# A change to a kernel

A Trainium2 kernel in raw Bass. Each change is traced through the code before it is run; then its result is given, and at the end why.

## The inputs

From the reference program:

~~~python
D_MODEL = 1024
BATCH = 1
SEQ = 256
DEPTH = 2
N_MIXERS = 3
N_HEADS = 8
HEAD_DIM = D_MODEL // N_HEADS
ROT_DIM = HEAD_DIM // 4
ROPE_THETA = 500000.0
MOBA_BLOCK = 256
MOBA_TOPK = 3
Q_CHUNK = 16
POOL_WINDOWS = (2, 4, 8, 16)
N_POOL_GROUPS = len(POOL_WINDOWS)
POOL_GROUP_DIM = D_MODEL // N_POOL_GROUPS
CONV_WIDTH = 3
D_FF = 4 * D_MODEL
NORM_EPS = 1e-6
NEG_INF = -1e30
CHUNK = 64
N_A_LAYERS = DEPTH // 2
N_B_LAYERS = DEPTH - N_A_LAYERS
MLA_HEADS = 8
Q_LORA = 384
KV_LORA = 256
NOPE_DIM = 128
ROPE_DIM = 64
V_DIM = 128
ROPE_THETA_2 = 10000.0
Q_BLOCK = 128
B_HEADS = 16
B_HEAD_DIM = 64
LEFT_CHUNKS = 8
BAND = (LEFT_CHUNKS + 1) * CHUNK
MAX_REL = 256
REL_TABLE = MAX_REL + CHUNK
D_FF_2 = -(-8 * D_MODEL // (3 * 256)) * 256
EPS = 1e-6
_drawn_inputs = setup_inputs
def setup_inputs(seed=0):
    out = dict(first_inputs(seed))
    for name, value in second_inputs(seed + 1).items():
        if name != "x":
            out[name + "_2"] = value
    return out
def setup_inputs(seed=0):
    import zlib
    import numpy as np
    out = dict(_drawn_inputs(seed))
    spreads = {}
    factors = {'norm_mix': 4.478, 'mla_g_q_2': 4.225, 'b_rel_table_2': 3.767}
    for name, (base, spread) in spreads.items():
        noise = np.random.default_rng([zlib.crc32(name.encode()), seed]).standard_normal(out[name].shape)
        drawn = base * np.exp(spread * noise) if base else spread * noise
        out[name] = __import__('jax').numpy.asarray(drawn.astype(out[name].dtype))
    for name, factor in factors.items():
        out[name] = (out[name] * factor).astype(out[name].dtype)
    return out
~~~

## The kernel

This version passes the check below. Parts that the changes do not touch are left out, as marked.

~~~python
from contextlib import ExitStack
import concourse.bass as bass
from concourse import mybir
F32 = mybir.dt.float32
F32R = mybir.dt.float32r
I32 = mybir.dt.int32
ALU = mybir.AluOpType
ACT = mybir.ActivationFunctionType
P = 128
T = 256
TT = T // P
D = 1024
# ... lines 13 to 16 left out
SLOTS = 4
# ... lines 18 to 40 left out
def plan():
    def add(kind, n, width=W):
        first = len(CHUNKS)
        CHUNKS.extend((kind, i, width) for i in range(n))
        return first
    def mlp(layer):
        first = len(CHUNKS)
# ... lines 48 to 54 left out
        first = len(CHUNKS)
# ... lines 56 to 79 left out
AT = plan()
# ... lines 81 to 83 left out
def place():
    ffn = {AT["ffn0"] + m for m in range(2, 3 * NF)} | {AT["ffn1"] + m for m in range(2, 3 * NF)}
    slot, prev, nth = [], [], []
    last = [-SLOTS + s for s in range(SLOTS)]
# ... lines 88 to 93 left out
        last[s] = c
# ... lines 95 to 106 left out
def two_blocks(nc, a, out):
    with ExitStack() as ctx:
# ... lines 109 to 168 left out
        ps = ctx.enter_context(nc.psum_tensor("ps", [P, 8 * HALF], F32))
        def bank(b, lo=0, hi=HALF):
# ... lines 171 to 174 left out
        w_used = sem("w_used")
# ... lines 176 to 191 left out
        x_ready = sem("x_ready")
# ... lines 193 to 199 left out
        acc_part = sem("acc_part")
# ... lines 201 to 225 left out
        v_copied = sem("v_copied")
        kT_copied = sem("kT_copied")
        vs_copied = sem("vs_copied")
# ... lines 229 to 252 left out
        mlp = [Ffn("mlp0", AT["mlp0"]), Ffn("mlp1", AT["mlp1"])]
        ffn = [Ffn("ffn0", AT["ffn0"]), Ffn("ffn1", AT["ffn1"])]
        moba = Attn("moba", 8, 128.0 ** -0.5, 0)
        mla = Attn("mla", 8, 192.0 ** -0.5, 16)
        chk = Attn("chk", 16, 1.0, 32)
        mla.by_row = q_scale
        XR = {"mix0": 0, "mlp0": 1, "mix1": 2, "mlp1": 3, "final": 4, "pre0": 5, "fpre0": 6,
              "kvsrc": 7, "pre1": 7, "fpre1": 8}
        TURN = {"mix0": 0, "mlp0": 1, "mlp1": 2, "pre0": 3, "lora": 4, "fpre0": 5, "kvsrc": 6,
                "pre1": 7, "fpre1": 8}
        XSR = {"mix0": 0, "mlp0": 1, "mix1": 2, "mlp1": 3, "pre0": 4, "lora": 5, "fpre0": 6,
               "kvsrc": 7, "pre1": 8, "fpre1": 9}
        ACTN = {"mix0": 0, "mlp0": 1, "mix1": 2, "mlp1": 3, "pre0": 4, "lora": 5, "fpre0": 6,
                "kvsrc": 7, "pre1": 8, "fpre1": 9}
        ACC = {"wo": 0, "mlp0": 1, "mlp1": 2, "mwo": 3, "ffn0": 4, "bwo": 5, "ffn1": 6}
# ... lines 268 to 274 stand in the diff
        POSTS = {"post0": "fpre0", "fpost0": "kvsrc", "post1": "fpre1"}
        GATE, UP = 6, 4
        def turned_bank(name, p):
            return 4 + (p % 2 if name in SPLIT_ENTRY else p)
        def quarter(name, p):
            h, t = (p % 2, p // 2) if name in BY_TILES else (p // 2, p % 2)
            return h, t, slice(h * HALF, (h + 1) * HALF)
        def act_quarter(acts, name, p):
            h, t, _ = quarter(name, p)
            return acts[:, 4 * h:4 * h + 4, t * P:(t + 1) * P]
# ... lines 285 to 294 left out
        LORA_PARTS = ((0, 0, 3), (1, 0, 3), (0, 3, 6), (1, 3, 6))
# ... lines 296 to 306 left out
        def source(kind, i):
# ... lines 308 to 313 left out
            if kind == "wa":
# ... lines 315 to 348 left out
        def row(name, lo=0, hi=D):
# ... lines 350 to 356 left out
        def _(sp):
# ... lines 358 to 416 left out
            for t in range(TT):
                for h in range(2):
                    sp.wait_ge(x_ready, 4 * 9 + 2 * t + h + 1)
# ... lines 420 to 422 left out
        BOTH = "both token tiles"
        def norm_stat(name, t, what, lo=0, hi=1):
# ... lines 425 to 432 left out
        def _(pool):
# ... lines 434 to 471 left out
            wait_row(pool, "kvsrc")
# ... lines 473 to 485 left out
        def split_stats(act, sum_squares, root, name, done, acc):
            for t in range(TT):
                for h in range(2):
                    p = 2 * t + h
                    act.wait_ge(*((acc_part, 3 * acc + p + 1) if p < 3 else (w_used, done)))
# ... lines 491 to 495 left out
        def post_stats(act, sum_squares, root, name, done, acc):
            act.wait_ge(acc_part, 3 * acc + 2)
# ... lines 498 to 515 left out
        def _(act):
# ... lines 517 to 527 left out
            def hi_before(c):
                while cursor[0] < NCH and PREV[cursor[0]] < c:
                    hi_next()
# ... lines 531 to 554 left out
            def root(name, t, width=1):
                count = 2 if t is BOTH else 1
                act.wait_ge(var_ready, 2 * NORM[name] + (2 if t is BOTH else t + 1))
                nc.scalar.activation(norm_stat(name, t, 2, 0, width), norm_stat(name, t, 1, 0, width),
                                     ACT.Sqrt).then_inc(root_ready, count)
            def stats(name, rooted=True):
                for t in range(TT):
                    act.wait_ge(x_ready, x_done(name, t))
# ... lines 563 to 567 left out
            def copy_turned(name, parts=range(4)):
                for p in parts:
                    act.wait_ge(turned, 4 * TURN[name] + p + 1)
                    nc.scalar.activation(act_quarter(act_hi, name, p),
                                         bank(turned_bank(name, p)).rearrange("p (k t) -> p k t", t=P),
                                         ACT.Copy).then_inc(act_hi_ready, 1)
# ... lines 574 to 715 left out
            def copy_qkv(i):
                n = QKV_ORDER[i]
                hi_before(2 * i + 1)
# ... lines 719 to 727 left out
            hi_before(10)
# ... lines 729 to 732 left out
            attention(moba, AT["wo"], last_values)
            hi_before(AT["wo"] + 2)
            copy_turned("mlp0")
            stats("mlp0")
            mlp_layer(mlp[0], 0)
            hi_before(mlp[0].first + 31)
            for t in range(TT):
                for h in range(2):
                    p = 2 * t + h
                    act.wait_ge(x_ready, 4 * XR["mix1"] + p + 1)
                    if t:
                        act.wait_ge(squares, squares_before("mix1") + p - 1)
                    sum_squares("mix1", t, x[:, t, h * HALF:(h + 1) * HALF], HALF, h)
                root("mix1", t)
                if t == 0:
                    act.wait_ge(scale_ready, 4)
                    nc.scalar.activation(band[:, :, 0:T], const_band[:, :, 0:T], ACT.Copy,
                                         scale=norm_stat("mix1", 0, 6)).then_inc(band_first, 1)
# ... lines 751 to 753 left out
            hi_before(AT["pool"])
            copy_turned("mlp1")
            stats("mlp1")
            mlp_layer(mlp[1], 1)
            hi_before(mlp[1].first + 31)
            copy_turned("pre0", (0, 1))
# ... lines 760 to 765 stand in the diff
                sum_squares("pre0", t, x[:, t, :], D)
# ... lines 767 to 772 stand in the diff
                sum_squares("lora", t, lora_acc(t, 0, QL), QL, 0)
                sum_squares("lora", t, lora_acc(t, QL, QL + KVL), KVL, 1)
            def copy_lora(p):
                t, k0, k1 = LORA_PARTS[p]
                act.wait_ge(turned, 4 * TURN["lora"] + p + 1)
                n = min(k1, 5) - k0
                b = LORA_BANKS[p]
                nc.scalar.activation(act_hi[:, k0:k0 + n, t * P:(t + 1) * P],
# ... lines 781 to 794 left out
                    nc.scalar.activation(kT[:, 4 * j + 2 * b:4 * j + 2 * b + 2, :].rearrange("p h t -> p (h t)"),
                                         bank((2, 0)[j] + b), ACT.Copy).then_inc(kn_copied, 1)
            def copy_values(j):
                act.wait_ge(w_used, AT["ukv"] + j + 1)
# ... lines 799 to 824 stand in the diff
                    copy_keys(1)
                if h == 3:
                    copy_values(1)
            attention(mla, AT["mwo"], last_heads)
            hi_before(AT["mwo"] + 2)
            split_stats(act, sum_squares, root, "post0", AT["mwo"] + 4, ACC["mwo"])
            ffn_layer(ffn[0], "fpre0", "post0")
            hi_before(ffn[0].first + 32)
            split_stats(act, sum_squares, root, "fpost0", ffn[0].first + 33, ACC["ffn0"])
# ... lines 834 to 837 left out
            copy_turned("kvsrc", (0,))
            root("fpost0", 1)
            copy_turned("kvsrc", (1,))
            hi_before(AT["kvk"])
            copy_turned("kvsrc", (2, 3))
            copy_keys_rest(0)
            hi_before(AT["kvk"] + 1)
            stats("kvsrc", rooted=False)
            copy_keys_rest(1)
            root("kvsrc", BOTH)
            preload(ACT.Exp)
            hi_before(AT["kvk"] + 2)
            copy_keys_rest(2)
            hi_before(AT["kvk"] + 3)
            copy_keys_rest(3)
            act.wait_ge(diagonal_ready, 2 * SPREAD["kvsrc"] + 2)
# ... lines 854 to 863 stand in the diff
            pair_step(chk, 1)
            for j in range(2, KT + 1):
                pair_step(chk, j)
                if j < KT - 2:
                    hi_half()
            split_stats(act, sum_squares, root, "post1", AT["bwo"] + 4, ACC["bwo"])
            ffn_layer(ffn[1], "fpre1", "post1")
            post_stats(act, sum_squares, root, "fpost1", ffn[1].first + 33, ACC["ffn1"])
        @block.vector
        def _(dve):
# ... lines 874 to 883 left out
            def lo_before(c):
                while cursor[0] < NCH and PREV[cursor[0]] < c:
                    lo_next()
# ... lines 887 to 898 left out
            def lo_next():
                if half_done[0]:
                    lo_half()
                    return
                q = cursor[0]
                lo_part(SLOT[q], CHUNKS[q][2], q + 1)
                cursor[0] += 1
            def mean_square(name, t, widths=(D,), before=None):
                dve.wait_ge(squares, squares_after(name, 1 if t is BOTH else t))
                for tile in (range(TT) if t is BOTH and before else (t,)):
                    for i, w in enumerate(widths):
                        ins = nc.vector.tensor_scalar(norm_stat(name, tile, 1, i, i + 1),
                                                      norm_stat(name, tile, 0, i, i + 1),
                                                      norm_stat(before, tile, 4) if before else 1.0 / w, EPS,
                                                      ALU.mult, ALU.add)
                ins.then_inc(var_ready, 2 if t is BOTH else 1)
            def inverse_root(name, t, widths=(D,), mean=True, before=None):
# ... lines 916 to 920 left out
                dve.wait_ge(root_ready, 2 * NORM[name] + (2 if t is BOTH else t + 1))
# ... lines 922 to 936 left out
            def norm(name):
# ... lines 938 to 962 left out
            def gained(name, p):
# ... lines 964 to 967 left out
                dve.wait_ge(x_ready, 4 * XR[level] + p + 1 if name in BY_QUARTERS + BY_TILES else x_done(name, t))
# ... lines 969 to 976 left out
            def split_turned(name, parts=range(4)):
                for p in parts:
                    dve.wait_ge(act_hi_ready, 4 * ACTN[name] + p + 1)
                    nc.vector.tensor_tensor(act_quarter(act_lo, name, p),
                                            bank(turned_bank(name, p)).rearrange("p (k t) -> p k t", t=P),
                                            act_quarter(act_hi, name, p).bitcast(F32), ALU.subtract)\
                        .then_inc(act_lo_ready, 1)
# ... lines 984 to 1048 left out
            def update_x(name, t):
# ... lines 1050 to 1055 left out
                for h in range(2):
                    cols = slice(h * HALF, (h + 1) * HALF)
                    nc.vector.scalar_tensor_tensor(out=x[:, t, cols], in0=y_gained[:, t, cols],
                                                   scalar=norm_stat(name, t, 6), in1=x[:, t, cols],
                                                   op0=ALU.mult, op1=ALU.add).then_inc(x_ready, 1)
                if t == TT - 1:
                    dve.sem_inc(row_used, 2)
            def post(name, before=None, then=None):
                wait_row(dve, name)
                for t in range(TT):
# ... lines 1066 to 1068 left out
                    for h in range(2):
                        cols = slice(h * HALF, (h + 1) * HALF)
                        nc.vector.scalar_tensor_tensor(out=x[:, t, cols], in0=xs[:, t, cols],
                                                       scalar=norm_stat(name, t, 6), in1=x[:, t, cols],
                                                       op0=ALU.mult, op1=ALU.add).then_inc(x_ready, 1)
# ... lines 1074 to 1076 left out
            def sum_entry(name, waits):
                def add(p):
                    h, t, cols = quarter(name, p)
                    dve.wait_ge(*waits[p])
                    nc.vector.tensor_tensor(x[:, t, cols], x[:, t, cols], bank(2 * t + h), ALU.add)\
                        .then_inc(x_ready, 1)
# ... lines 1083 to 1153 left out
            def mlp_layer(f, between=None):
                n0, last = f.first, f is mlp[1]
# ... lines 1156 to 1238 left out
            dve.sem_inc(x_ready, 4)
# ... lines 1240 to 1311 left out
            def pool_entry():
                def st(t, k, lo=0, hi=1):
                    return norm_stat("mix1", t, k, lo, hi)
                def add(p):
                    t, h = p // 2, p % 2
                    cols = slice(h * HALF, (h + 1) * HALF)
                    dve.wait_ge(*((acc_part, 3 * ACC["mlp0"] + p + 1) if p < 3 else (w_used, mlp[0].first + 32)))
                    nc.vector.scalar_tensor_tensor(out=x[:, t, cols], in0=bank(p), scalar=norm_stat("mlp0", t, 4),
                                                   in1=x[:, t, cols], op0=ALU.mult, op1=ALU.add).then_inc(x_ready, 1)
# ... lines 1321 to 1328 left out
                def newton(t):
                    dve.wait_ge(root_ready, 2 * NORM["mix1"] + t + 1)
# ... lines 1331 to 1336 left out
                gained("mix1", 0)
                add(1)
                gained("mix1", 1)
# ... lines 1340 to 1343 left out
                gained("mix1", 2)
                variance(1)
                gained("mix1", 3)
# ... lines 1347 to 1350 left out
            mlp_layer(mlp[0], scale_pool_weights)
            pool_entry()
            lo_before(mlp[0].first + 29)
            for b in range(4):
                dve.wait_ge(act_hi_ready, 4 * ACTN["mix1"] + b + 1)
                nc.vector.tensor_tensor(act_lo[:, 2 * b:2 * b + 2, :], by_token(bank(4 + b)),
                                        act_hi[:, 2 * b:2 * b + 2, :].bitcast(F32), ALU.subtract).then_inc(act_lo_ready, 1)
            lo_before(mlp[0].first + 31)
            sum_entry("mlp1", [(pool_part, p + 1) for p in range(3)] + [(w_used, AT["pool"] + 1)])
            late_roots("mlp1", square=True)
            def both_gains():
                wait_row(dve, "final")
                wait_row(dve, "pre0")
                link(nc.vector.tensor_tensor(row("pre0"), row("pre0"), row("final"), ALU.mult))
            mlp_layer(mlp[1], both_gains)
            for p in range(4):
                h, t, cols = quarter("pre0", p)
                dve.wait_ge(*((acc_part, 3 * ACC["mlp1"] + p + 1) if p < 3 else (w_used, mlp[1].first + 32)))
# ... lines 1369 to 1386 stand in the diff
            link(nc.vector.tensor_scalar(norm_stat("final", BOTH, 4), norm_stat("final", BOTH, 4), 1.0 / D, None,
                                         ALU.mult))
# ... lines 1389 to 1395 stand in the diff
            def rope_keys(t):
                k0 = QL + KVL
                tmp = [junk[:, D - (q + 1) * ROT2:D - q * ROT2] for q in range(4)]
                rope((lora_acc(t, k0, k0 + ROT2), lora_acc(t, k0 + ROT2, k0 + 2 * ROT2)),
                     (xs[:, t, k0:k0 + ROT2], xs[:, t, k0 + ROT2:k0 + 2 * ROT2]),
                     cos[:, t, ROT1:NA], sin[:, t, ROT1:NA], ROT2, tmp).then_inc(kr_roped, 1)
            def split_lora(p):
                t, k0, k1 = LORA_PARTS[p]
                n = min(k1, 5) - k0
                dve.wait_ge(act_hi_ready, 4 * ACTN["lora"] + p + 1)
                if k1 == 6:
                    dve.wait_ge(kr_copied, t + 1)
                nc.vector.tensor_tensor(
                    act_lo[:, k0:k0 + n, t * P:(t + 1) * P],
                    bank(LORA_BANKS[p], 0, n * P).rearrange("p (k t) -> p k t", t=P),
                    act_hi[:, k0:k0 + n, t * P:(t + 1) * P].bitcast(F32), ALU.subtract)\
                    .then_inc(act_lo_ready, 1)
# ... lines 1413 to 1427 stand in the diff
            link(nc.vector.tensor_tensor(norm_stat("pre0", BOTH, 4), norm_stat("pre0", BOTH, 6),
                                         norm_stat("pre0", BOTH, 6), ALU.mult))
            dve.wait_ge(squares, squares_after("lora", 1))
# ... lines 1431 to 1435 left out
            for t in range(TT):
                ins = nc.vector.tensor_scalar(norm_stat("lora", t, 1, 0, 2), norm_stat("lora", t, 1, 0, 2),
                                              norm_stat("pre0", t, 4), EPS, ALU.mult, ALU.add)
# ... lines 1439 to 1445 left out
            for t in range(TT):
                ins = nc.vector.tensor_scalar(norm_stat("lora", t, 6, 0, 2), norm_stat("lora", t, 5, 0, 2),
                                              norm_stat("pre0", t, 6), None, ALU.mult)
            link(ins)
            k0 = QL + KVL
            dve.wait_ge(kr_roped, 2)
            for t in range(TT):
                nc.vector.tensor_scalar(xs[:, t, QL:k0], xs[:, t, QL:k0], norm_stat("lora", t, 6, 1, 2), None,
                                        ALU.mult)
                nc.vector.tensor_scalar(xs[:, t, k0 + 64:k0 + 128], xs[:, t, k0:k0 + 64], norm_stat("pre0", t, 6),
                                        None, ALU.mult)
                link(nc.vector.tensor_scalar(xs[:, t, k0:k0 + 64], xs[:, t, k0:k0 + 64], norm_stat("pre0", t, 6),
                                             None, ALU.mult))
                dve.sem_inc(xs_ready, 1)
            nc.vector.tensor_scalar(q_scale[:, 0, :], norm_stat("lora", BOTH, 6), mla.scale, None, ALU.mult)
            link(nc.vector.tensor_scalar(q_scale[:, 1, :], norm_stat("lora", BOTH, 6), -mla.scale, None, ALU.mult))
# ... lines 1462 to 1468 left out
            lo_before(AT["wa"] + 3)
# ... lines 1470 to 1476 left out
            def copy_values(j):
                dve.wait_ge(w_used, AT["ukv"] + j + 1)
                nc.vector.tensor_copy(V[:, 1, j * HALF:(j + 1) * HALF], bank((1, 3)[j])).then_inc(v_copied, 1)
            copy_values(0)
            lo_before(AT["uqr"] + 1)
            def last_heads(h):
                if h == 2:
                    lo_before(AT["uqr"] + 2)
                if h == 3:
                    copy_values(1)
                if h == mla.heads - 1:
                    for t in range(TT):
                        link(nc.vector.tensor_scalar(x[:, t, :], x[:, t, :], norm_stat("final", t, 6), None,
                                                     ALU.mult))
                if h == mla.heads + 3:
                    premix("post0")
            attention(mla, lambda h: (chunked[:, P:T], chunked), AT["mwo"], last_heads)
            lo_before(AT["mwo"] + 2)
            post_entry("post0")
            ffn_layer(ffn[0], "fpre0", "post0")
            post_entry("fpost0", "fpre0")
# ... lines 1498 to 1501 left out
            lo_before(AT["kvk"] - 2)
            update_x("fpost0", 0)
            lo_before(AT["kvk"] - 1)
# ... lines 1505 to 1507 left out
            lo_before(AT["kvk"])
            diagonals("kvsrc")
            lo_before(AT["kvk"] + 1)
            sum_keys(2)
            lo_before(AT["kvk"] + 2)
            sum_keys(3)
            copy_scales("kvsrc")
            nc.vector.tensor_scalar(query_row[:, :], scale_row[:, :], 64.0 ** -0.5, None, ALU.mult)
            dve.wait_ge(keys_summed, 4)
            for j in range(4):
                nc.vector.tensor_tensor(kT[:, 2 * j:2 * j + 2, :], kT[:, 2 * j:2 * j + 2, :], scales_2, ALU.mult)\
                    .then_inc(kT_copied, 1)
                if j == 0:
                    lo_before(AT["kvk"] + 3)
            for p in range(4):
                gained("pre1", p)
# ... lines 1524 to 1533 stand in the diff
                                        query_scales_2, ALU.mult).then_inc(qT_copied, 1)
            def biases(h):
                dve.wait_ge(bias_loaded[h % 8], 32 * (h // 8 + 1))
                return (bias[:, h % 8, P - 1::-1], bias[:, h % 8, ::-1])
            for j in range(4):
                lo_before(AT["bq"] + j)
# ... lines 1540 to 1555 left out
            ffn_layer(ffn[1], "fpre1", "post1")
            post("fpost1", "fpre1")
        @block.tensor
        def _(pe):
            def wait_chunk(value):
                pe.wait_ge(lo_ready, value)
            def product(dst, left, right, start, stop, **kw):
                nc.tensor.matmul(dst, lhsT=left[0], rhs=right[0], start=start, stop=False, **kw)
                nc.tensor.matmul(dst, lhsT=left[0], rhs=right[1], start=False, stop=False, **kw)
                return nc.tensor.matmul(dst, lhsT=left[1], rhs=right[0], start=False, stop=stop, **kw)
            def slot(c):
                s = SLOT[c]
                return (whi[:, s, :], wlo[:, s, :])
            def cols(w, lo, hi):
# ... lines 1570 to 1576 stand in the diff
                    nc.tensor.matmul(bank(b, 0, T), lhsT=ident, rhs=const[:, C_BAND:C_BAND + T],
                                     start=True, stop=True)
            def turn(name, blocks=((0, 4), (4, 8)), parts=range(4)):
                if name == "mix0":
                    pe.wait_ge(const_loaded, 16)
                    for _ in range(8):
                        nc.tensor.matmul(bank(7, 0, P), lhsT=ident, rhs=ident, start=True, stop=True)
                for p in parts:
                    h, t, _ = quarter(name, p)
                    if name in BUSY:
                        keep_busy(BUSY[name][p], 7)
                    pe.wait_ge(xs_ready, 4 * XSR[name] + p + 1)
                    k0, k1 = blocks[h]
                    for k in range(k0, k1):
                        ins = nc.tensor.transpose(bank(turned_bank(name, p), (k - k0) * P, (k - k0 + 1) * P),
                                                  xs[:, t, k * P:(k + 1) * P], ident)
                    ins.then_inc(turned, 1)
                if name in BUSY and 3 in parts:
                    keep_busy(BUSY[name][4], 0)
            def turn_lora(p):
                t, k0, k1 = LORA_PARTS[p]
                pe.wait_ge(xs_ready, 4 * XSR["lora"] + p + 1)
                for k in range(k0, k1):
                    ins = nc.tensor.transpose(bank(LORA_BANKS[p], (k - k0) * P, (k - k0 + 1) * P),
                                              xs[:, t, k * P:(k + 1) * P], ident)
                ins.then_inc(turned, 1)
            def wait_acts(name, count=4):
# ... lines 1604 to 1610 stand in the diff
                    for k in rows_of:
                        ins = product(bank(2 * t + half), left(k0 + k, t),
# ... lines 1613 to 1620 stand in the diff
                    for k in range(KT):
                        if enter and f == 0 and k % 4 == 0:
                            wait_acts(enter, 3 + k // 4 if enter in BY_TILES else 2 + 2 * (k // 4))
                        ins = product(bank(b, f * T, (f + 1) * T),
                                      cols(w, k * FC + f * P, k * FC + (f + 1) * P), acts(k),
                                      start=k == 0, stop=k == KT - 1)
                return ins
            def wide_out(w, b, enter=None):
                for f in range(2):
                    for k in range(KT):
                        if enter and f == 0 and k % 4 == 0:
                            wait_acts(enter, 3 + k // 4 if enter in BY_TILES else 2 + 2 * (k // 4))
# ... lines 1633 to 1639 left out
            def enter_by_tiles(name, w, b):
                turn(name, parts=(0, 1))
                keep_busy(BUSY_ENTRY[name], 7)
                for t in range(TT):
                    for kh in range(2):
                        wait_acts(name, 2 * t + kh + 1)
                        for f in range(2):
                            if (t, kh, f) == (0, 1, 1):
                                turn(name, parts=(2, 3))
                            main, rest = (half[:, f, t * P:(t + 1) * P] for half in wide(b))
                            both = bank(b + f).rearrange("p (a t) -> p a t", t=T)[:, :, t * P:(t + 1) * P]
                            for k in range(4 * kh, 4 * kh + 4):
# ... lines 1652 to 1663 left out
                                           rhs=probs[:, t, 0:P], start=True, stop=True)
                ins.then_inc(scale_row_made, 1)
            def head_out(first, k, final, tiles=range(TT)):
                c = first + k // 2
# ... lines 1668 to 1677 stand in the diff
                        for half in range(2):
                            ins = product(bank(2 * t + half), acts(k, t * P, (t + 1) * P),
                                          cols(slot(c), at + half * HALF, at + (half + 1) * HALF),
                                          start=k == 0, stop=False, skip_group_check=True)
                    if k % 2 and tiles[-1] == TT - 1:
# ... lines 1683 to 1691 left out
            def attention(at, score, value, w_o, final, fill):
                for h in range(at.heads + 3):
# ... lines 1694 to 1701 left out
                    if h < 4:
                        keep_busy(BUSY[at][h], 7)
# ... lines 1704 to 1744 left out
            def pairs_from(at, first, score, value, w_o, final):
                for j in range(first, KT + 1):
                    k = j - 2
                    turn_pair(at, j - 1, 0)
                    if k:
                        head_out(w_o, k - 1, final, (1,))
                    turn_pair(at, j - 1, 1)
                    pe.wait_ge(at.o_lo, k + 1)
                    head_out(w_o, k, final, (0,))
# ... lines 1754 to 1756 left out
                head_out(w_o, KT - 2, final, (1,))
                pe.wait_ge(at.o_lo, KT)
                head_out(w_o, KT - 1, final, (0,))
                head_out(w_o, KT - 1, final, (1,))
            def mlp_layer(f, norm, final):
                n0 = f.first
                def up(c, i, value, b, early=False):
                    wait_chunk(value)
                    if not early:
                        pe.wait_ge(f.summed, i - 1)
                    wide_out(slot(c), b).then_inc(w_used, 1)
                def down(c, i, value, first=False, last=False):
# ... lines 1769 to 1776 stand in the diff
                down(n0 + 2, 0, n0 + 3, first=True)
                with pe.Fori(0, (NM - 2) // 2) as n:
                    for u in range(2):
                        c = n0 + 3 + 2 * u
                        up(c, n * 2 + 2 + u, n * 4 + (c + 1), (GATE, UP)[u])
                        down(c + 1, n * 2 + 1 + u, n * 4 + (c + 2))
                down(n0 + 31, NM - 1, n0 + 32, last=True)
            def ffn_layer(f, norm):
                n0 = f.first
                def gate_up(c, i, value, first=False, spread=False):
                    wait_chunk(value)
                    if first:
                        enter_by_tiles(norm, slot(c), GATE).then_inc(w_used, 1)
                    else:
                        pe.wait_ge(f.summed, i * 2 - 1)
                        wide_out(slot(c), GATE).then_inc(w_used, 1)
                    if spread:
                        spread_scales(norm)
                    wait_chunk(value + 1)
                    if not first:
                        pe.wait_ge(f.summed, i * 2)
                    wide_out(slot(c + 1), UP).then_inc(w_used, 1)
                def down(c, i, value, first=False, last=False):
# ... lines 1800 to 1807 stand in the diff
                with pe.Fori(2, NF) as i:
                    gate_up(n0 + 5, i, i * 3 + (n0 + 6 - 6))
                    down(n0 + 7, i - 1, i * 3 + (n0 + 8 - 6))
                down(n0 + 32, NF - 1, n0 + 33, last=True)
            turn("mix0")
            def qkv_products(i, kh):
                c = 2 * i + kh
                if c == 0:
                    wait_acts("mix0", 2)
                    for h in range(2):
                        pe.wait_ge(*((lo_ready, 1) if h else (first_half_lo, 1)))
                        for t in range(TT):
                            for k in range(2 * h, 2 * h + 2):
                                ins = product(bank(t), acts(k, t * P, (t + 1) * P),
                                              cols(slot(c), k * HALF, (k + 1) * HALF), start=k == 0, stop=False)
# ... lines 1823 to 1825 left out
                if i >= 2 and kh == 0:
                    pe.wait_ge(qkv_a, i - 1)
                    pe.wait_ge(qkv_v, i - 1)
                if i == 0:
                    wait_acts("mix0", 2 * kh + 2)
                for t in range(TT):
                    for k in range(4):
                        ins = product(bank(2 * (i % 2) + t), acts(4 * kh + k, t * P, (t + 1) * P),
                                      cols(slot(c), k * HALF, (k + 1) * HALF),
                                      start=kh == 0 and k == 0, stop=kh == 1 and k == 3)
# ... lines 1836 to 1868 left out
            attention(moba,
                      lambda h, t, o: nc.tensor.matmul(o, lhsT=qT[:, h, t * P:(t + 1) * P], rhs=kT[:, h, keys(t)],
                                                       start=True, stop=True),
                      lambda h, k: V[:, k, h * HD1:(h + 1) * HD1], AT["wo"], TILES, last_values)
            mlp_layer(mlp[0], "mlp0", TILES)
            pe.wait_ge(masks_loaded, 16)
            keep_busy(5, 7)
            for t in range(TT):
                lo, hi = ((0, T), (T, 3 * P))[t]
                pe.wait_ge(xs_ready, 4 * XSR["mix1"] + 2 * t + 2)
# ... lines 1879 to 1887 left out
            for n, (h, t) in enumerate(TILES):
                wait_acts("mix1", 2 * h + 2)
                for g in (2 * h, 2 * h + 1):
                    for k in range(2):
                        ins = product(bank(2 * t + h, (g % 2) * FC, (g % 2 + 1) * FC),
                                      acts(2 * g + k, t * P, (t + 1) * P),
                                      cols(slot(c), (2 * g + k) * FC, (2 * g + k + 1) * FC),
# ... lines 1895 to 1901 stand in the diff
                for j in (2 * half, 2 * half + 1):
                    c = AT["wa"] + j
                    wait_chunk(c + 1)
                    for k in range(2):
                        for lo, hi in ((0, 352), (352, 704)):
                            ins = product(lora_acc(t, lo, hi), acts(2 * j + k, t * P, (t + 1) * P),
                                          cols(slot(c), k * 704 + lo, k * 704 + hi),
# ... lines 1909 to 1911 left out
                    if n == 3 and j == 2:
                        turn_lora(0)
                if n < 2:
                    turn("pre0", parts=(2 + n,))
                if n == 2:
                    ins.then_inc(acc_wa, 1)
            def queries_of(t, k):
                return product(bank(6 + t), acts(k, t * P, (t + 1) * P),
                               cols(slot(AT["uqr"]), k * HALF, (k + 1) * HALF), start=k == 0, stop=k == 2)
# ... lines 1921 to 1929 stand in the diff
            ins.then_inc(w_used, 1)
            pe.wait_ge(squares, squares_after("lora", 1))
            pe.wait_ge(kr_roped, 2)
            for j in range(2):
                c = AT["uq"] + j
                wait_chunk(c + 1)
                for h in range(4):
                    for k in range(3):
                        at = k * HALF + h * P
                        ins = product(bank((2, 4)[j] + h // 2, (h % 2) * T, (h % 2 + 1) * T),
                                      cols(slot(c), at, at + P), acts(k), start=k == 0, stop=k == 2)
                ins.then_inc(w_used, 1)
                if j == 0:
                    turn_lora(2)
                    turn_lora(3)
            def keys_up(j):
                c = AT["ukv"] + j
                wait_chunk(c + 1)
                for h in range(4):
                    for k in range(2):
                        ins = product(bank((2, 0)[j] + h // 2, (h % 2) * T, (h % 2 + 1) * T),
                                      cols(slot(c), k * D + h * 256, k * D + h * 256 + 128), acts(3 + k),
                                      start=k == 0, stop=k == 1)
                ins.then_inc(k_done, 1)
            def values_up(j):
                c = AT["ukv"] + j
                for t in range(TT):
                    for k in range(2):
                        vals = tuple(w[:, k * D:(k + 1) * D].rearrange("p (h d) -> p h d", d=256)[:, :, 128:256]
                                     for w in slot(c))
                        ins = product(bank((0, 2)[j] + t), acts(3 + k, t * P, (t + 1) * P), vals,
                                      start=k == 0, stop=k == 1)
                ins.then_inc(w_used, 1)
            wait_acts("lora", 4)
# ... lines 1964 to 1970 stand in the diff
                for t in range(TT):
                    ins = nc.tensor.transpose(bank(4 + q // 2, (q % 2) * T + t * P, (q % 2) * T + (t + 1) * P),
# ... lines 1973 to 1978 stand in the diff
                if h == 2:
                    pe.wait_ge(vs_copied, 1)
                    pe.wait_ge(v_copied, 1)
                    keys_up(1)
                if h == 3:
                    values_up(1)
                if h == 4:
                    pe.wait_ge(kn_copied, 4)
                    pe.wait_ge(vs_copied, 2)
                    pe.wait_ge(v_copied, 2)
# ... lines 1989 to 1993 left out
            attention(mla, mla_score, lambda h, k: V[:, k, h * HD1:(h + 1) * HD1], AT["mwo"], TILES, last_heads)
            ffn_layer(ffn[0], "fpre0")
            for j in range(4):
                c = AT["kvk"] + j
                wait_chunk(c + 1)
                if j == 0:
                    enter_by_tiles("kvsrc", slot(c), GATE).then_inc(w_used, 1)
# ... lines 2001 to 2003 left out
                wide_out(slot(c), (GATE, UP)[j % 2]).then_inc(w_used, 1)
            spread_scales("kvsrc")
            for n in range(2):
                if n:
                    pe.wait_ge(kT_copied, 1)
# ... lines 2009 to 2033 stand in the diff
                tiles_out(slot(c), 3 - j, columns=(0,))
                if j == 2:
                    pe.wait_ge(qT_copied, 2)
# ... lines 2037 to 2039 left out
                tiles_out(slot(c), 3 - j, columns=(1,)).then_inc(w_used, 1)
# ... lines 2041 to 2044 left out
            pairs_from(chk, 2, chunk_score, chunk_value, AT["bwo"], TILES)
            ffn_layer(ffn[1], "fpre1")
# ... lines 2047 to 2087 left out
~~~

## The check

Each version is built for the chip and then run in the instruction-level simulator with its race detector on. The run must end, and the outputs must be finite and agree with the reference within bounds. A version can fail by a data race, a semaphore race, a deadlock, NaN or inf, wrong values, a read of memory that it has not written, or a refusal by the build. The simulator fills memory that was never written with NaN and refuses most reads of bytes that still belong to an earlier tile.

## Change 1, to the kernel above

~~~diff
--- before.py
+++ after.py
@@ -268,7 +268,7 @@
         BY_QUARTERS = ("final", "pre0")
         def x_done(name, t):
             return 4 * XR[name] + (3 + t if name in BY_QUARTERS else 2 * (t + 1))
-        BY_TILES = ("mlp0", "mix1", "mlp1", "fpre0", "kvsrc", "pre1", "fpre1")
+        BY_TILES = ("mlp0", "mix1", "mlp1", "fpre0", "kvsrc", "fpre1")
         TAKEN_AT = {"pre0": "final"}
         SPREAD = {"fpre0": 0, "kvsrc": 1, "fpre1": 2}
         SPLIT_ENTRY = ("mlp0", "mlp1", "fpre0", "kvsrc", "fpre1")
@@ -760,6 +760,7 @@
             hi_before(AT["wa"])
             stats("final")
             copy_turned("pre0", (2,))
+            hi_before(AT["wa"] + 1)
             for t in range(TT):
                 act.wait_ge(x_ready, x_done("pre0", t))
                 act.wait_ge(squares, squares_after("pre0", t) - 1)
@@ -767,6 +768,7 @@
                 if t == 0:
                     copy_turned("pre0", (3,))
             hi_before(AT["wa"] + 2)
+            root("pre0", BOTH)
             def lora_squares(t):
                 act.wait_ge(kr_roped, t + 1)
                 act.wait_ge(squares, squares_after("lora", t) - 2)
@@ -799,26 +801,25 @@
                 nc.scalar.activation(V[:, 0, j * HALF:(j + 1) * HALF], bank((0, 2)[j]), ACT.Copy)\
                     .then_inc(vs_copied, 1)
             copy_lora(0)
+            hi_before(AT["wa"] + 3)
             lora_squares(0)
             copy_lora(1)
             lora_squares(1)
-            root("pre0", BOTH)
-            hi_before(AT["wa"] + 3)
+            hi_before(AT["wa"] + 4)
             act.wait_ge(var_ready, 2 * NORM["lora"] + 2)
             nc.scalar.activation(stat[:, 2, 2 * NORM["lora"]:2 * NORM["lora"] + 2, :],
                                  stat[:, 1, 2 * NORM["lora"]:2 * NORM["lora"] + 2, :], ACT.Sqrt)\
                 .then_inc(root_ready, 2)
             preload(ACT.Exp)
-            hi_before(AT["wa"] + 4)
             copy_q(0)
             copy_lora(2)
             copy_lora(3)
             hi_before(AT["uqr"] + 1)
             copy_q(1)
             copy_keys(0)
-            copy_values(0)
             copy_qr(act, 0)
             copy_qr(act, 1)
+            copy_values(0)
             hi_before(AT["uqr"] + 2)
             def last_heads(h):
                 if h == 2:
@@ -854,10 +855,11 @@
             for n in range(2):
                 c = AT["kvv"] + 2 * n
                 hi_before(c + 1)
+                if n:
+                    copy_turned("pre1")
                 act.wait_ge(w_used, c + 2)
                 nc.scalar.activation(V2[:, 0, n * HALF:(n + 1) * HALF], bank(2 * n), ACT.Copy,
                                      scale=norm_stat("kvsrc", 0, 6)).then_inc(vs_copied, 1)
-            copy_turned("pre1")
             hi_before(AT["bq"] + 2)
             pair_step(chk, 0)
             hi_before(AT["bq"] + 3)
@@ -1369,18 +1371,18 @@
                 nc.vector.scalar_tensor_tensor(out=x[:, t, cols], in0=bank(2 * t + h), scalar=norm_stat("mlp1", t, 4),
                                                in1=x[:, t, cols], op0=ALU.mult, op1=ALU.add).then_inc(x_ready, 1)
                 gained("pre0", p)
-                if p == 1:
-                    lo_before(mlp[1].first + 30)
                 if p == 2:
                     split_turned("pre0", (0,))
-            split_turned("pre0", (1,))
+                    lo_before(mlp[1].first + 30)
+                    split_turned("pre0", (1,))
+            lo_next()
+            mean_square("final", BOTH)
             lo_before(AT["wa"])
-            mean_square("final", BOTH)
+            split_turned("pre0", (2,))
             for p in range(4):
                 h, t, cols = quarter("pre0", p)
                 nc.vector.tensor_tensor(x[:, t, cols], x[:, t, cols], row("final")[:, cols], ALU.mult)\
                     .then_inc(x_ready, 1)
-            split_turned("pre0", (2,))
             inverse_root("final", BOTH, mean=False)
             link(nc.vector.tensor_tensor(norm_stat("final", BOTH, 4), norm_stat("final", BOTH, 6),
                                          norm_stat("final", BOTH, 6), ALU.mult))
@@ -1389,7 +1391,6 @@
             split_turned("pre0", (3,))
             dve.wait_ge(x_ready, 4 * XR["pre0"] + 4)
             dve.sem_inc(row_used, 2)
-            lo_before(AT["wa"] + 2)
             def lora_gained(t):
                 nc.vector.tensor_tensor(xs[:, t, 0:QL + KVL], lora_acc(t, 0, QL + KVL), row("lora", 0, QL + KVL),
                                         ALU.mult).then_inc(xs_ready, 1)
@@ -1413,15 +1414,17 @@
             wait_row(dve, "lora")
             dve.wait_ge(acc_wa, 1)
             lora_gained(0)
+            mean_square("pre0", BOTH, before="final")
+            lo_before(AT["wa"] + 1)
+            split_lora(0)
             rope_keys(0)
-            split_lora(0)
             dve.wait_ge(w_used, AT["wa"] + 4)
             lora_gained(1)
             dve.wait_ge(xs_ready, 4 * XSR["lora"] + 2)
             release_row()
-            mean_square("pre0", BOTH, before="final")
+            rope_keys(1)
             split_lora(1)
-            rope_keys(1)
+            lo_before(AT["wa"] + 2)
             inverse_root("pre0", BOTH, mean=False, before="final")
             def lora_stat(k):
                 return stat[:, k, 2 * NORM["lora"]:2 * NORM["lora"] + 2, :]
@@ -1524,10 +1527,11 @@
             for n in range(2):
                 c = AT["kvv"] + 2 * n
                 lo_before(c + 1)
+                if n:
+                    split_turned("pre1")
                 dve.wait_ge(w_used, c + 2)
                 nc.vector.tensor_scalar(V2[:, 1, n * HALF:(n + 1) * HALF], bank(2 * n + 1),
                                         norm_stat("kvsrc", 1, 6), None, ALU.mult).then_inc(v_copied, 1)
-            split_turned("pre1")
             def copy_queries(j):
                 dve.wait_ge(w_used, AT["bq"] + j + 1)
                 nc.vector.tensor_tensor(qT[:, 2 * j:2 * j + 2, :], by_token(bank((4, 5, 1, 0)[j])),
@@ -1570,7 +1574,7 @@
                 return (w[0][:, lo:hi], w[1][:, lo:hi])
             def acts(k, lo=0, hi=T):
                 return (act_hi[:, k, lo:hi], act_lo[:, k, lo:hi])
-            BUSY = {"pre0": (2, 1, 0, 0, 0), moba: (0, 0, 0, 0), mla: (0, 0, 0, 0)}
+            BUSY = {moba: (0, 0, 0, 0), mla: (0, 0, 0, 0)}
             BUSY_ENTRY = {"mlp0": 3, "mlp1": 3, "fpre0": 7, "kvsrc": 7, "fpre1": 7}
             def keep_busy(n, b):
                 for _ in range(n):
@@ -1604,7 +1608,7 @@
                 pe.wait_ge(act_lo_ready, 4 * ACTN[name] + count)
             QUARTERS = [(h, t) for h in range(2) for t in range(TT)]
             TILES = [(h, t) for t in range(TT) for h in range(2)]
-            def rows_out(w, k0, left, first, last, final=None, rows_of=(0, 1), tiles=range(TT)):
+            def rows_out(w, k0, left, first, last, final=None, rows_of=(0, 1), tiles=range(TT), turned_amid=None):
                 for n, (half, t) in enumerate(final or TILES):
                     if t not in tiles:
                         continue
@@ -1613,8 +1617,10 @@
                                       cols(w, k * D + half * HALF, k * D + (half + 1) * HALF),
                                       start=first and k == 0, stop=last and k == 1,
                                       skip_group_check=True)
-                    if final and n < 3:
-                        ins.then_inc(acc_part, 1)
+                    if final:
+                        ins.then_inc(*((acc_part, 1) if n < 3 else (w_used, 1)))
+                    if turned_amid and n >= 2:
+                        turn(turned_amid, parts=(n - 2,))
                 return ins
             def tiles_out(w, b, enter=None, columns=(0, 1)):
                 for f in columns:
@@ -1668,10 +1674,7 @@
                 if k % 2 == 0 and tiles[0] == 0:
                     wait_chunk(c + 1)
                 if k == KT - 1:
-                    ins = rows_out(slot(c), k - 1, lambda k, t: acts(k, t * P, (t + 1) * P), False, True, final, (1,),
-                                   tiles)
-                    if tiles[-1] == TT - 1:
-                        ins.then_inc(w_used, 1)
+                    rows_out(slot(c), k - 1, lambda k, t: acts(k, t * P, (t + 1) * P), False, True, final, (1,), tiles)
                 else:
                     at = (k % 2) * D
                     for t in tiles:
@@ -1769,8 +1772,11 @@
                     wait_chunk(value)
                     pe.wait_ge(f.lo_done, i + 1)
                     hi, lo = (last_hhi, last_hlo) if last else (hhi, hlo)
-                    rows_out(slot(c), 0, lambda k, t: (hi[:, k, t * P:(t + 1) * P], lo[:, k, t * P:(t + 1) * P]),
-                             first, last, final if last else None).then_inc(w_used, 1)
+                    ins = rows_out(slot(c), 0, lambda k, t: (hi[:, k, t * P:(t + 1) * P], lo[:, k, t * P:(t + 1) * P]),
+                                   first, last, final if last else None,
+                                   turned_amid="pre0" if last and norm == "mlp1" else None)
+                    if not last:
+                        ins.then_inc(w_used, 1)
                 wait_chunk(n0 + 1)
                 enter_by_tiles(norm, slot(n0), GATE).then_inc(w_used, 1)
                 up(n0 + 1, 1, n0 + 2, UP, early=True)
@@ -1800,8 +1806,10 @@
                     wait_chunk(value)
                     pe.wait_ge(f.lo_done, i + 1)
                     hi, lo = (last_hhi, last_hlo) if last else (hhi, hlo)
-                    rows_out(slot(c), 0, lambda k, t: (hi[:, k, t * P:(t + 1) * P], lo[:, k, t * P:(t + 1) * P]),
-                             first, last, TILES if last else None).then_inc(w_used, 1)
+                    ins = rows_out(slot(c), 0, lambda k, t: (hi[:, k, t * P:(t + 1) * P], lo[:, k, t * P:(t + 1) * P]),
+                                   first, last, TILES if last else None)
+                    if not last:
+                        ins.then_inc(w_used, 1)
                 gate_up(n0, 0, n0 + 1, True)
                 gate_up(n0 + 2, 1, n0 + 3, spread=True)
                 down(n0 + 4, 0, n0 + 5, first=True)
@@ -1895,7 +1903,6 @@
                                       start=k == 0, stop=k == 1)
                 ins.then_inc(pool_part if n < 3 else w_used, 1)
             mlp_layer(mlp[1], "mlp1", QUARTERS)
-            turn("pre0", parts=(0, 1))
             for n in range(4):
                 half, t = n // 2, n % 2
                 wait_acts("pre0", n + 1)
@@ -1921,9 +1928,9 @@
             wait_chunk(AT["uqr"] + 1)
             wait_acts("lora", 1)
             for k in range(3):
+                if k == 2:
+                    turn_lora(1)
                 queries_of(0, k)
-            turn_lora(1)
-            keep_busy(2, 4)
             wait_acts("lora", 2)
             for k in range(3):
                 ins = queries_of(1, k)
@@ -1964,7 +1971,6 @@
             pe.wait_ge(kr_copied, 2)
             pe.wait_ge(qn_copied, 2)
             keys_up(0)
-            values_up(0)
             pe.wait_ge(qr_roped, 1)
             pe.wait_ge(qn_copied, 4)
             for q in range(4):
@@ -1973,6 +1979,7 @@
                                               qr_tok[:, t, q * P:(q + 1) * P], ident)
                 if q % 2:
                     ins.then_inc(qr_turned, 1)
+            values_up(0)
             pe.wait_ge(kn_copied, 2)
             pe.wait_ge(qrT_copied, 2)
             def last_heads(h):
@@ -2009,25 +2016,28 @@
                 for kh in range(2):
                     c = AT["kvv"] + 2 * n + kh
                     wait_chunk(c + 1)
+                    if n and kh:
+                        pe.wait_ge(kT_copied, 4)
+                        turn("pre1", parts=(0, 1))
                     for t in range(TT):
                         for k in range(4):
                             ins = product(bank(2 * n + t), acts(4 * kh + k, t * P, (t + 1) * P),
                                           cols(slot(c), k * HALF, (k + 1) * HALF),
                                           start=kh == 0 and k == 0, stop=kh == 1 and k == 3)
                     ins.then_inc(w_used, 1)
-            pe.wait_ge(kT_copied, 4)
-            turn("pre1")
+            turn("pre1", parts=(2, 3))
             def chunk_score(h, t, o):
                 lo = 64 * (h % 2)
                 return nc.tensor.matmul(o, lhsT=qT[lo:lo + 64, h // 2, t * P:(t + 1) * P],
                                         rhs=kT[lo:lo + 64, h // 2, keys(t)], start=True, stop=True)
             def chunk_value(h, k):
                 return V2[:, k, h * 64:(h + 1) * 64]
-            pe.wait_ge(vs_copied, 4)
-            pe.wait_ge(v_copied, 4)
             for j in range(4):
                 c = AT["bq"] + j
                 wait_chunk(c + 1)
+                if j == 2:
+                    pe.wait_ge(vs_copied, 4)
+                    pe.wait_ge(v_copied, 4)
                 if j < 2:
                     tiles_out(slot(c), 4 + j, "pre1" if j == 0 else None).then_inc(w_used, 1)
                     continue
~~~

### Trace

1. Hunks in order.
- `BY_TILES` loses `"pre1"`: this affects `quarter`, the x_ready wait in `gained`, and the `wait_acts` counts in `tiles_out`.
- ACT: `hi_before(AT["wa"]+1)` is added before the pre0 squares. `root("pre0", BOTH)`, `hi_before(wa+3)`, `hi_before(wa+4)` and `copy_values(0)` move. `copy_turned("pre1")` moves before the n=1 V2 copy.
- DVE: in the pre0 entry loop `lo_before(first+30)` and `split_turned("pre0", (1,))` now sit in the `p == 2` branch. A bare `lo_next()` is added. `mean_square("final")`, `split_turned (2,)`, `mean_square("pre0")`, the lora steps and `split_turned("pre1")` move.
- PE: `BUSY["pre0"]` and `keep_busy(2, 4)` go. `rows_out` increments w_used itself at n=3 and can call `turn` after n=2 and n=3. `turn_lora(1)` and `values_up(0)` move. `turn("pre1")` is split around the last kvv products. The waits `vs_copied 4` and `v_copied 4` move to `j == 2`.

2. w_used accounting. Does the final chunk still count once? With `final` set, n=0..2 increment acc_part and n=3 increments w_used. Both orders end with (1,1), so n=3 is last. `head_out(..., (0,))` issues n=0,1 and `(1,)` issues n=2,3. The callers now increment only for `if not last`. The count is one per chunk, and this closes.

3. `turned_amid="pre0"`. After n=2, `turn` part 0 waits xs_ready 4*4+1=17 and writes bank 4. After n=3, part 1 waits for 18 and writes bank 5. DVE has issued `gained("pre0", 0)` and `gained("pre0", 1)` after acc_part values from n=0 and n=1, so there is no cycle. Banks 4 and 5 held UP results. The printed `pe.wait_ge(f.lo_done, i + 1)` precedes the turn as it did before. The placement of `last_hhi` relative to `act_hi` is left out, so no finding rests on it.

4. DVE entry loop by hand. For "pre0", quarter gives p=0 (h0,t0), p=1 (h0,t1), p=2 (h1,t0), p=3 (h1,t1). The add reads `bank(2 * t + h)`: banks 0, 2, 1, 3.
- Before: adds 0, 1, 2, split(0), add 3, split(1).
- After: adds 0, 1, 2, split(0), `lo_before(first+30)`, split(1), then add 3 from bank 3.
So act_lo_ready for part 1 (value 4*4+2=18) is now posted before bank 3 is read. What does PE do on that value?

5. PE consumer: `for n in range(4): half, t = n // 2, n % 2; wait_acts("pre0", n + 1)`, then products into `lora_acc(t, lo, hi)` for (0,352) and (352,704). n=1 is half 0, t=1 and waits act_lo_ready 18. Where is lora_acc(1)? Its definition is left out, so the printed uses must decide.
- `lora_gained` reads columns 0 to 640 as one run matching `xs[:, t, 0:QL + KVL]`. Each 352-column product must fit one 512-column bank (the Trainium skill's PSUM page gives one bank per matmul output). A contiguous 704 cut at 352 therefore starts at column 160 of a bank and covers 160..511 of it and 0..351 of the next. Each token tile occupies two adjacent banks.
- Banks 6 and 7 receive pre0 parts 2 and 3 between the n=0, n=1 and n=2 products, before being copied, so neither can hold a running accumulator.
- Bank 4 is excluded: the passing code ran `keep_busy(2, 4)` before PE waited for the lora squares and the second `rope_keys`. A bank-4 tile beginning at 160, or its second half beginning at 0, would overlap busy columns if they are the usual T=256 wide. The body of `keep_busy` writes `bank(b, 0, T)`.
- Bank 5 has no admissible neighbour. Two disjoint adjacent pairs from banks 0..3 are {0,1} and {2,3}.
- Tile 0 is not {2,3}: n=0 waits only for split(0), which in the passing code preceded add 3 on bank 3. So lora_acc(1) is banks 2 and 3.

6. Is n=1's write to bank 3 ordered after DVE's add 3 by anything else?
- `turn("pre0", parts=(2,))` between n=0 and n=1 waits xs_ready 16+3=19, posted by `gained` at p=2. That is before add 3.
- `wait_chunk(c + 1)` for wa and wa+1: mlp1 has 32 chunks over 4 slots. If the slots rotate, their PREV values are first+28 and first+29, so `lo_before(first+30)` finishes them, also before add 3. `place` is partly left out. Rotation fits the mlp `Fori`, whose body uses four consecutive slots.
- n=0 itself waits only for part 0.
- w_used first+32 orders PE before DVE, not the reverse.
The old guard was the position of split(1) after the loop, and it is gone. PE can start bank 3 with `start=True` while DVE's `scalar_tensor_tensor` still reads it, or before. The PSUM page also says that a TensorE write and a VectorE read in one bank and quadrant collide. This is an unordered write after read.

7. Deadlock check on ACT `hi_before(wa+1)`, now ahead of `copy_turned("pre0", (3,))`. It needs chunk wa released. Half 0 is used by n=0 and n=1, and neither needs part 3. The release lines are left out, but wa's last use is in n=1. PE reaches n=1 after parts 0..1 are split and part 2's xs is ready, so no cycle is shown. `root("pre0")` waits on `mean_square("pre0")`, which follows `lora_gained(0)` and needs acc_wa at n=2; part 3 is already copied by then. This closes.

8. pre1. Parts 0 and 1 are now h=0 for both tiles, so ACT rewrites act_hi rows 0..3, while the kvv n=1, kh=1 products read rows 4..7. The kh=0 matmuls precede the transposes, and matmuls finish in order. Parts 2 and 3 are turned after the kh=1 products. `wait_acts` becomes 2, then 4, matching the halves. `gained` waits x_done, 28+2(t+1), so the whole tile is ready. Bank 4 or 5 is overwritten at bq only after count 2. Banks 1 and 0 are rewritten at j=2,3 behind `vs_copied 4` and `v_copied 4`. This closes.

9. `values_up(0)` writes banks 0 and 1 after the transposes into 4 and 5. ACT `copy_values(0)` moved behind `copy_qr` likewise, and `qrT_copied` is awaited after both. No cycle shows.

10. Weighing: the accounting, the pre1 split and the lora moves close. The fault met first is in the pre0 entry. PE's n=1 product into lora_acc(1), bank 3, is released by split(1), now ahead of DVE's p=3 read of bank 3. The ordering is missing on every schedule, so the race detector should report it before any value is compared. The remaining doubt is the unprinted bank map and slot order.

Verdict before the run: it fails with a data race (chance of passing: 13 in 100).

### Result

The version failed with a data race.

~~~text
PsumBankConflict: PSUM bank conflict (core 0): PE WRITE(ps) and the earlier DVE READ(ps) both use PSUM bank 3, partitions 0-31, and nothing orders them: the earlier instruction is DVE instruction #383 and engine PE is only synchronized with DVE instructions through #382.
Prior Instruction I-2003 : DVE TensorScalarPtr wait:S[w_used]>=81 out=[dt.float32@x_set+1536:[[2048, 128], [1, 512]]] in=[dt.float32@ps_set+1536:[[4096, 128], [1, 512]], dt.float32@stat_set+238:[[392, 128], [1, 1]], dt.float32@x_set+1536:[[2048, 128], [1, 512]]] op0=AluOpType.mult reverse0=False op1=AluOpType.add reverse1=False apply_transpose=False is_tensor_scalar_addr=False is_scalar_tensor_tensor=True is_tensor_tensor_scan=False negate_second_output=False  update:S[x_ready]++1
Current Instruction I-4359 :  PE Matmult out=[dt.float32@ps_set+1536:[[4096, 128], [1, 352]]] in=[dt.float32r@whi_set+2400:[[8192, 128], [1, 352]], dt.float32r@act_set+128:[[4096, 128], [1, 128]]] start_tensor_calc=True stop_tensor_calc=False tile_size=(128, 128) tile_position=(0, 0) 
~~~

## Trying a fix

Steps 4 to 6 found this. DVE #383 is the p=3 add, waiting for w_used 81 and reading bank 3; PE's 352-column write is the second half of lora_acc(1) at n=1. The repair puts `split_turned("pre0", (1,))` behind that add; wait_acts then carries the order without another semaphore.

~~~diff
--- before.py
+++ after.py
@@ -1375,5 +1375,5 @@
                     split_turned("pre0", (0,))
                     lo_before(mlp[1].first + 30)
-                    split_turned("pre0", (1,))
+            split_turned("pre0", (1,))
             lo_next()
             mean_square("final", BOTH)
~~~

The act_lo_ready value 18 that PE awaits at n=1 is again posted after all four adds, so bank 3 is read before it is overwritten. The add needs only w_used 81, which PE raises before part 1's turn, so no cycle arises. Counts stay the same. The early transposes, bare `lo_next()`, lora order and pre1 split remain. Left-out waits there could hide a second fault, but the printed dependencies close. Chance of passing: 84 in 100.

The patched version passed the check.

The run in the simulator reported no race or other failure; the patched version was not run on a chip. The patch cures the fault by restoring the old order. It gives up one part of the change, splitting part 1 before the last add. A PE wait for x_ready 20 before the n=1 product would be another place to mend. The guess that left-out waits might hide a second fault was not borne out.

## Why change 1 failed

The deciding rule is the PSUM page's: a TensorE write and a VectorE read must not meet in one bank and quadrant, so something must order them. Before the change, `split_turned("pre0", (1,))` stood after the entry loop, so the value that `wait_acts` takes at n=1 also covered the last add. On a chip the result would depend on timing: the two accesses could collide, with an error status and wrong read data, or the PE write could come first and replace part of the mlp1 sum in bank 3 before the add read it.

The trace in hindsight. The forecast of the trace was right, and steps 4 to 6, which decided it, hold.

Step 5 derived banks 2 and 3 for `lora_acc(1)` without its definition, from its printed uses and from `keep_busy`, whose width is printed: it writes `bank(b, 0, T)` and the kernel sets `T = 256`. The message settles the second half: `ps_set+1536` is column 0 of bank 3. Step 6 assumed slot rotation, and slot 1 in I-4359 fits it: the wait at 81 makes the first wa chunk 81, and 81 mod 4 is 1. Step 3 left the placement of `last_hhi` open; the pass of the patched version shows no fault there in the simulator. The trace named no second fault, and none appeared.

To carry over. When a signal such as act_lo_ready is posted earlier in an engine's stream, list the reads and writes that used to precede it and now follow it. Check that the work it releases on another engine does not conflict with them, which in PSUM means the same bank and quadrant, unless another wait orders the two.
